# A change to a kernel

A Trainium2 kernel in raw Bass. Each change is traced through the code before it is run; then its result is given, and at the end why.

## The inputs

From the reference program:

~~~python
D_MODEL = 2048
BATCH = 1
SEQ = 256
DEPTH = 1
GLA_HEADS = 4
GLA_KEY_DIM = D_MODEL // 2
GLA_VALUE_DIM = D_MODEL
GLA_HEAD_K = GLA_KEY_DIM // GLA_HEADS
GLA_HEAD_V = GLA_VALUE_DIM // GLA_HEADS
GK_RANK = 16
GATE_LOGIT_NORMALIZER = 16.0
CHUNK = 64
CONV_WIDTH = D_MODEL
CONV_K = 3
FFN_HIDDEN = ((8 * D_MODEL + 3 * 256 - 1) // (3 * 256)) * 256
EPS = 1e-6
IN_SPLITS = [
    GLA_KEY_DIM,
    GLA_KEY_DIM,
    GLA_VALUE_DIM,
    GLA_VALUE_DIM,
    GK_RANK,
    CONV_WIDTH,
    CONV_WIDTH,
    CONV_WIDTH,
    D_MODEL,
    D_MODEL,
]
IN_COLS = int(sum(IN_SPLITS))
SPLIT_IDX = [int(i) for i in np.cumsum(IN_SPLITS)[:-1]]
HYENA_WIDTH = 1024
CONV_WIDTH_2 = 3
FILTER_EMB_DIM = 33
FILTER_HIDDEN = 64
DECAY_TARGET = 1e-2
FAST_DECAY_PCT = 0.3
SLOW_DECAY_PCT = 1.5
DECAY_SHIFT = 0.05
N_HEADS = 8
QK_NOPE_DIM = 128
QK_ROPE_DIM = 64
V_HEAD_DIM = 128
Q_LORA_RANK = 512
KV_LORA_RANK = 256
ROPE_THETA = 10000.0
Q_BLOCK = 128
ATTN_WIDTH = N_HEADS * V_HEAD_DIM
def setup_inputs(seed=0):
    out = dict(first_inputs(seed))
    for name, value in second_inputs(seed + 1).items():
        if name != "x":
            out[name + "_2"] = value
    return out
def setup_inputs(seed=0):
    import zlib
    import numpy as np
    out = dict(_drawn_inputs(seed))
    spreads = {}
    factors = {'b_gk_up': 2.764,
     'gla_norm_w': 5.776,
     'ffn_norm_w': 2.753,
     'hyena_conv_b_2': 2.846,
     'filt_b1_2': 3.19,
     'filt_b2_2': 2.746,
     'ffn_conv_b_2': 4.978}
    for name, (base, spread) in spreads.items():
        noise = np.random.default_rng([zlib.crc32(name.encode()), seed]).standard_normal(out[name].shape)
        drawn = base * np.exp(spread * noise) if base else spread * noise
        out[name] = __import__('jax').numpy.asarray(drawn.astype(out[name].dtype))
    for name, factor in factors.items():
        out[name] = (out[name] * factor).astype(out[name].dtype)
    return out
~~~

## The kernel

This version passes the check below. Parts that the changes do not touch are left out, as marked.

~~~python
from contextlib import ExitStack, contextmanager
import numpy as np
import concourse.bass as bass
from concourse import mybir
F32 = mybir.dt.float32
F32R = mybir.dt.float32r
ALU = mybir.AluOpType
ACT = mybir.ActivationFunctionType
AX = mybir.AxisListType
P = 128
D = 2048
S = 256
DT = D // P
EPS = 1e-6
FF = 5632
FT = FF // P
GROUPS = 2
GT = FT // GROUPS
KD = GT // 2
RAW = 4
SPLIT = 2
HEADS = 4
DK = 256
DV = 512
CH = 64
NCH = S // CH
RANK = 16
VEC = {}
# ... lines 29 to 38 left out
NVEC = _at
U_QKV, N_QKV = 0, 33
U_CONV, N_CONV = 33, 64
U_OUT, N_OUT = 97, 32
U_WO = 129
U_FF1 = 145
FF_UNITS = 2 * GT + 2 * DT
U_V = 17
T_V = 17
T_CONV = T_V + 2 * HEADS
T_OUT = T_CONV + N_CONV
T_WO = T_OUT + N_OUT
T_FF1 = T_WO + DT
FF_TILES = 2 * GT + DT
class Steps:
    def __init__(self, engine, sem):
        self.engine, self.sem, self.n, self.run = engine, sem, 0, 0
    def __call__(self, instruction):
        instruction.then_inc(self.sem, 1)
        self.n += 1
        return instruction
    def wait(self):
        self.engine.wait_ge(self.sem, self.n + self.run)
    @contextmanager
    def loop(self, count, per, start=0):
        with self.engine.Fori(start, start + count) as i:
            first, self.run = self.n, i * per + -start * per if start else i * per
            yield i
            assert self.n - first == per, (self.n - first, per)
        self.n, self.run = first + count * per, 0
def k_blocks(u, run=0):
    if isinstance(run, int):
        u += run
    if u >= N_UNITS:
        return None
    if U_UK <= u < U_HY2:
        return 8
    inside = u - (U_FF2 if u >= U_FF2 else U_FF1)
    return KD if 0 <= inside < GROUPS * FF_UNITS and inside % FF_UNITS >= 2 * GT else DT
ROUNDER = 1.5 * 2.0 ** 23
TURN = (6.28125, float(np.float32(2 * np.pi - 6.28125)))
PI_BELOW = 3.1415925
GATE_NORM = 16.0
POOL_WO = 1 + 2 * DT
POOL_FF1 = POOL_WO + 2 + 4 * DT
POOL_WO2 = POOL_FF1 + 1 + 2 * DT
HY = 1024
HT = HY // P
LQ, LKV = 512, 256
QT, KVT = LQ // P, LKV // P
NH = 8
ROPE = 64
QK_SCALE = (P + ROPE) ** -0.5
EMB, FILT = 33, 64
U_LAT = U_FF1 + GROUPS * FF_UNITS
U_HY = U_LAT + QT + KVT + 1
N_HY = 4
U_UQ = U_HY + N_HY
U_UK = U_UQ + 3
U_UV = U_UK + 2
# ... lines 99 to 101 left out
N_UNITS = U_FF2 + GROUPS * FF_UNITS
T_LAT = T_FF1 + GROUPS * FF_TILES
T_HY = T_LAT + QT + KVT + 1
T_UQ = T_HY + N_HY
T_UK = T_UQ + 12
T_UV = T_UK + 8
# ... lines 108 to 110 left out
V_LAT = 3 * DT + FT
V_MIX = V_LAT + DT
V_PRE = V_MIX + DT
V_FF2 = V_PRE + DT
G_FF2 = 2 * DT + 2 + FT
def build_program(nc, d, out):
    ctx = ExitStack()
    with ctx:
        base = -(-nc.sbuf_base // 32) * 32
        def at(name, offset, shape, dt=F32):
            return nc.alloc_sbuf_tensor_at(name, shape, dt, offset=base + offset)
        KB = 1024
        raw = at("raw", 0, [P, RAW, 2048])
        w_hi = at("w_hi", 32 * KB, [P, SPLIT, 2048], F32R)
        w_lo = at("w_lo", 48 * KB, [P, SPLIT, 2048], F32R)
        h = at("h", 64 * KB, [P, DT, S])
        xa = at("xa", 80 * KB, [P, DT, 2 * S], F32R)
# ... lines 128 to 133 left out
        vec = at("vec", misc + 9 * KB, [P, NVEC])
        ident = at("ident", misc + 11 * KB, [P, P])
        ones = at("ones", misc + 11 * KB + 512, [P, P])
        A = misc + 12 * KB
# ... lines 138 to 151 left out
        xf = at("xf", A + 32 * KB, [P, DT, S])
# ... lines 153 to 155 left out
        sq_all = at("sq_all", A + 59 * KB, [P, DT, S])
        gkl = at("gkl", A + 59 * KB, [RANK, S])
        w_gk = at("w_gk", A + 75 * KB, [RANK, 8 * P])
        mask_s = at("mask_s", A + 56 * KB, [P, 3 * P])
# ... lines 160 to 163 left out
        reset = at("reset", A + 48 * KB, [P, S])
        spare = at("spare", A + 83 * KB + 288, [P, 1])
# ... lines 166 to 178 left out
        B = A + 74 * KB + 512
# ... lines 180 to 185 left out
        XA = 80 * KB
# ... lines 187 to 214 left out
        USED_TOP = A + 83 * KB + 292
        assert base + USED_TOP <= nc.sbuf_usable_end, (base + USED_TOP, nc.sbuf_usable_end)
        acc = ctx.enter_context(nc.psum_tensor("acc", [P, 4, 512], F32))
        aux = ctx.enter_context(nc.psum_tensor("aux", [P, 4, 512], F32))
        def sem(name):
            return ctx.enter_context(nc.semaphore(name))
        vec_loaded = sem("vec_loaded")
        consts_loaded = sem("consts_loaded")
        x_loaded = [sem(f"x_loaded{g}") for g in range(4)]
        raw_loaded = [sem(f"raw_loaded{r}") for r in range(RAW)]
        hi_made = sem("hi_made")
        lo_made = sem("lo_made")
        hi_used = sem("hi_used")
        lo_used = sem("lo_used")
        small_made = sem("small_made")
        acc_free = sem("acc_free")
        op_f32 = sem("op_f32")
        op_hi = sem("op_hi")
        op_lo = sem("op_lo")
        gate_in = sem("gate_in")
        gate_out = sem("gate_out")
        sums_made = sem("sums_made")
# ... lines 237 to 309 left out
        folded = sem("folded")
# ... lines 311 to 313 left out
        fin_pool = sem("fin_pool")
        def column(name, tile):
            return vec[:, bass.ds(VEC[name] + tile, 1)]
        def bank(t):
            return (t + 3) % 4
        def hyena_unit(n):
            u, t = (U_HY + n, T_HY + n) if n < N_HY else (U_HY2 + n - N_HY, T_HY2 + n - N_HY)
            return u, t, n + HT if n < 2 * HT else n - 2 * HT
        LATENTS = ((0, QT), (QT, QT + KVT))
        block = ctx.enter_context(nc.Block())
        @block.sync
        def _(sp):
            sp.dma_start(vec[:], d["vec"]).then_inc(vec_loaded, 16)
            def load_x(g):
                sp.dma_start(h[:, 4 * g:4 * g + 4], d["x"][:, 4 * g:4 * g + 4]).then_inc(x_loaded[g], 16)
            def unit(u, run, src, index, width):
                if u >= RAW:
                    sp.wait_ge(lo_made, run + (u - (RAW - 1)))
                sp.dma_start(raw[:, u % RAW, 0:width], src[index]).then_inc(raw_loaded[u % RAW], 16)
            def load(u0, src, n, width):
                with sp.Fori(0, n // 4) as i:
                    for j in range(4):
                        unit(u0 + j, 4 * i, src, 4 * i + j, width)
            load_x(0)
            for u in range(5):
                unit(u, 0, d["w_in"], u, 2048)
                if u == 0:
                    for g in range(1, 4):
                        load_x(g)
            load(5, d["w_in"][5:], 124, 2048)
            load(U_WO, d["w_out"], 16, 2048)
            for g in range(GROUPS):
                load(U_FF1 + g * FF_UNITS, d["w_gate_up"][g], 2 * GT, 2048)
                load(U_FF1 + g * FF_UNITS + 2 * GT, d["w_down"][g], 2 * DT, KD * P)
            sp.wait_ge(op_lo, 2 * DT)
            sp.dma_start(rope[:], d["rope"]).then_inc(tables_loaded, 16)
            sp.dma_start(rot[:], d["rot"]).then_inc(tables_loaded, 16)
            for n in range(QT + KVT + 1 + N_HY):
                unit(U_LAT + n, 0, d["w_in_2"], n, 2048)
            for u in range(U_UQ, U_UK):
                unit(u, 0, d["w_uq"], u - U_UQ, 2048)
            for u in range(U_UK, U_HY2):
                unit(u, 0, d["w_ukv"], u - U_UK, 1024)
            rest = d["w_in_2"][U_UQ - U_LAT:]
            load(U_HY2, rest, 8, 2048)
            sp.wait_ge(lo_used, U_HY2)
            for buffer, name in ((f_in, "f_in"), (w_f1, "w_f1"), (w_f2, "w_f2"), (f_col, "f_col"), (w_f3, "w_f3")):
                sp.dma_start(buffer[:], d[name]).then_inc(filt_loaded, 16)
            load(U_HY2 + 8, rest[8:], 4, 2048)
            sp.wait_ge(attn_scores, NH)
            sp.dma_start(window[0][:], d["window"][:, 0]).then_inc(win_loaded[0], 16)
            unit(U_HY2 + 12, 0, rest, 12, 2048)
            unit(U_HY2 + 13, 0, rest, 13, 2048)
            sp.wait_ge(attn_read, NH)
            sp.wait_ge(filt_sin, 2)
            sp.dma_start(window[1][:], d["window"][:, 1]).then_inc(win_loaded[1], 16)
            sp.dma_start(dft[:], d["dft"]).then_inc(dft_loaded, 16)
            sp.dma_start(idft[:], d["idft"]).then_inc(dft_loaded, 16)
            for n in range(14, 20):
                unit(U_HY2 + n, 0, rest, n, 2048)
            for u in range(U_WO2, U_WO2 + 4):
                unit(u, 0, d["w_out_2"], u - U_WO2, 2048)
            load(U_WO2 + 4, d["w_out_2"][4:], 12, 2048)
            for g in range(GROUPS):
                load(U_FF2 + g * FF_UNITS, d["w_up"][g], 2 * GT, 2048)
                load(U_FF2 + g * FF_UNITS + 2 * GT, d["w_down_2"][g], 2 * DT, KD * P)
            for g, made, number in ((1, fin_sum, 1), (2, fin_sum, 2), (0, fin_pool, 2), (3, fin_sum, 3)):
                sp.wait_ge(made, number)
                sp.dma_start(out[:, 4 * g:4 * g + 4], h[:, 4 * g:4 * g + 4]).then_inc(out_stored, 16)
            sp.wait_ge(out_stored, 64)
        @block.scalar
        def _(act):
            step = Steps(act, act_step)
            act.dma_start(ones[:], d["ones"]).then_inc(consts_loaded, 16)
            act.dma_start(ident[:], d["ident"]).then_inc(consts_loaded, 16)
            act.dma_start(w_gk[:], d["w_gk_up"]).then_inc(consts_loaded, 16)
            act.dma_start(mask_s[:], d["mask"]).then_inc(consts_loaded, 16)
            act.dma_start(reset[:], d["reset"]).then_inc(consts_loaded, 16)
            def settle():
                act.sem_inc(act_settled, 1)
            def split(u, run=0):
                if k_blocks(u, run) is None:
                    return
                kt = k_blocks(u, run)
                act.wait_ge(raw_loaded[u % RAW], run * 4 + 16 * (u // RAW + 1))
                if u >= SPLIT:
                    act.wait_ge(hi_used, run + (u - 1))
                    act.wait_ge(lo_made, run + (u - 1))
                act.activation(w_hi[:, u % SPLIT, 0:kt * P], raw[:, u % RAW, 0:kt * P], ACT.Copy).then_inc(hi_made, 1)
            def mixed(t, run, done, n=1):
                b = bank(t)
                act.wait_ge(lo_used, done)
                act.wait_ge(acc_free, run + (t + (3 if n == 1 else 4)))
                if n == 1:
                    act.activation(small[:, b % 2], acc[:, b, S:2 * S], ACT.Copy).then_inc(small_made, 1)
                else:
                    act.activation(small[:], acc[:, b:b + 2, S:2 * S], ACT.Copy).then_inc(small_made, 2)
            def prepare(function):
                step.wait()
                step(act.activation(spare[:], vec[:, 0:1], function))
            def root(number):
                act.wait_ge(var_made, number)
                act.activation(scale2[:], scale2[:], ACT.Sqrt).then_inc(std_made, 1)
            for g in range(4):
                act.wait_ge(op_f32, 4 * g + 4)
                act.activation(xa[:, 4 * g:4 * g + 4, 0:S], xf[:, 4 * g:4 * g + 4], ACT.Copy).then_inc(op_hi, 4)
                if g in (0, 3):
                    split(g // 3)
            for g in range(4):
                act.activation(sq_all[:, 4 * g:4 * g + 4], h[:, 4 * g:4 * g + 4], ACT.Square).then_inc(sums_made, 1)
            def gates(piece):
                if piece == 3:
                    act.wait_ge(gate_in, 1)
                    step(act.activation(e_b[:], e_nb[:], ACT.Abs))
                if piece == 4:
                    step.wait()
                    step(act.activation(e_b[:], e_b[:], ACT.Exp, scale=-1.0))
                if piece == 5:
                    step.wait()
                    act.activation(e_b[:], e_b[:], ACT.Ln, bias=1.0).then_inc(gate_out, 1)
                if piece == 10:
                    act.wait_ge(gate_in, 2)
                    step(act.activation(e_b[:], e_nb[:], ACT.Exp, scale=1.0 / GATE_NORM))
                if piece == 11:
                    step(act.activation(e_end[:], e_end[:], ACT.Exp, scale=1.0 / GATE_NORM))
                if piece == 12:
                    step.wait()
                    act.activation(e_nb[:], e_nb[:], ACT.Exp, scale=-1.0 / GATE_NORM).then_inc(gate_out, 1)
            split(2)
            mixed(0, 0, 1)
            root(1)
            for j in range(1, 17):
                split(j + 2)
                mixed(j, 0, j + 1)
                gates(j)
            act.wait_ge(turned, 1)
            act.activation(rstd_t[:], aux[:, 0, 0:S:P], ACT.Copy).then_inc(turned_read, 1)
            with act.Fori(0, HEADS // 2) as i:
                for g in range(2):
                    for m in range(4):
                        u = U_V + 4 * g + m
                        split(u + 2, 8 * i)
                    act.wait_ge(lo_used, 8 * i + (U_V + 4 * g + 4))
                    act.wait_ge(turned_read, 1)
                    for c in range(2):
                        act.activation(v_tok[:, bass.ds(2 * i + g, 1), c], acc[:, bank(T_V + 2 * g + c)], ACT.Copy,
                                       scale=rstd_t[:, c:c + 1]).then_inc(small_made, 1)
            def head_part(hd, slot):
                if slot == 3:
# ... lines 463 to 468 left out
                if slot == 6:
                    act.wait_ge(o_scale, hd + 1)
                    act.wait_ge(o_squared, 2 * hd + 2)
                    for c in range(2):
                        act.activation(o_n[:, c], aux[:, c], ACT.Copy, scale=o_rstd[:, c:c + 1]).then_inc(o_read, 1)
                if slot == 7:
                    act.wait_ge(turned, hd + 2)
# ... lines 476 to 535 left out
                def down(run, tiles):
                    for j in range(4):
                        split(u1 + 2 * j + 2, run)
                        split(u1 + 2 * j + 3, run)
                        mixed(t1 + j, tiles, run + (u1 + 2 * j + 2))
                        if g == GROUPS - 1:
                            act.wait_ge(op_f32, tiles + (3 * DT + FT + 1 + j))
                            settle()
                            act.activation(xa[:, bass.ds(tiles + j, 1), 0:S], tmp[:, 2], ACT.Copy).then_inc(op_hi, 1)
# ... lines 545 to 558 left out
            def stage_heads(i):
                act.activation(qh[:], q_n[:, 2 * i:2 * i + 2], ACT.Copy).then_inc(head_q, 1)
                act.activation(kh[:], k_n[:, 2 * i:2 * i + 2], ACT.Copy).then_inc(head_q, 1)
# ... lines 562 to 647 left out
            def gain_branch(a, b):
                for m in range(a, b):
                    act.wait_ge(pool_step, POOL_FF1 + 2 * m + 2)
                    act.activation(branch[:, m], branch[:, m], ACT.Copy, scale=column("post_mix_gain", m)).then_inc(branch_gained, 1)
# ... lines 652 to 689 left out
                def down(run, tiles):
                    for j in range(4):
                        split(u1 + 2 * j + 2, run)
                        split(u1 + 2 * j + 3, run)
                        mixed(t1 + j, tiles, run + (u1 + 2 * j + 2))
# ... lines 695 to 697 left out
            def gain_output(a, b):
                for m in range(a, b):
                    act.wait_ge(pool_step, POOL_WO2 + 2 * m + 2)
                    act.activation(ff_out[:, m], ff_out[:, m], ACT.Copy, scale=column("post_ffn_gain", m)).then_inc(out_gained, 1)
            gain_output(0, 9)
            root(HEADS + 11)
            gain_output(9, DT)
        @block.gpsimd
        def _(pool):
            def sums_of_squares(free, base, first, source, square):
                pool.wait_ge(sums_done, free)
                pool.memset(ssum[:], 0.0).then_inc(pool_step, 1)
                with pool.Fori(0, DT) as i:
                    pool.wait_ge(h_new, i + (first + 1))
                    pool.wait_ge(pool_step, 2 * i + (base + 1))
                    pool.tensor_tensor(square[:], source[:, bass.ds(i, 1)], source[:, bass.ds(i, 1)], ALU.mult).then_inc(pool_step, 1)
                    pool.wait_ge(pool_step, 2 * i + (base + 2))
                    pool.tensor_tensor(ssum[:], ssum[:], square[:], ALU.add).then_inc(pool_step, 1)
            def fold(tiles, made, number, order):
                into = tiles[:, 4 * order[0]:4 * order[0] + 4]
                for n, g in enumerate(order[1:]):
                    pool.wait_ge(made, n + 2)
                    if n:
                        pool.wait_ge(folded, number + n)
                    pool.tensor_tensor(into, into, tiles[:, 4 * g:4 * g + 4], ALU.add).then_inc(folded, 1)
            fold(sq_all, sums_made, 0, (0, 1, 2, 3))
            pool.memset(ssum[:], 0.0).then_inc(pool_step, 1)
            with pool.Fori(0, DT) as i:
                pool.wait_ge(h_new, i + 1)
                pool.wait_ge(pool_step, 2 * i + 1)
                pool.tensor_tensor(sq[:], h[:, bass.ds(i, 1)], h[:, bass.ds(i, 1)], ALU.mult).then_inc(pool_step, 1)
                pool.wait_ge(pool_step, 2 * i + 2)
# ... lines 730 to 773 left out
        def _(dve):
            step = Steps(dve, dve_step)
            def split(u, run=0):
                if k_blocks(u, run) is None:
                    return
                kt = k_blocks(u, run)
                dve.wait_ge(hi_made, run + (u + 1))
                if u >= SPLIT:
                    dve.wait_ge(lo_used, run + (u - 1))
                dve.tensor_tensor(w_lo[:, u % SPLIT, 0:kt * P], raw[:, u % RAW, 0:kt * P],
                                  w_hi[:, u % SPLIT, 0:kt * P], ALU.subtract).then_inc(lo_made, 1)
            def total(t, run, n=1):
                b = bank(t)
                if step.n:
                    step.wait()
                dve.wait_ge(small_made, run + (t + n))
                if n == 1:
                    dve.tensor_tensor(tmp[:, b % 2], acc[:, b, 0:S], small[:, b % 2], ALU.add).then_inc(acc_free, 1)
                else:
                    dve.tensor_tensor(tmp[:, 0:2], acc[:, b:b + 2, 0:S], small[:], ALU.add).then_inc(acc_free, 2)
                dve.wait_ge(acc_free, run + (t + n + 4))
            rstd2 = rstd[:].rearrange("p (a s) -> p a s", a=1).broadcast_to([P, 2, S])
            def scaled_pair():
                step(dve.tensor_tensor(tmp[:, 0:2], tmp[:, 0:2], rstd2, ALU.mult))
                step.wait()
            def norm(sums, number, source, width):
                dve.wait_ge(sums_done, sums)
                dve.tensor_scalar(scale2[:], source, 1.0 / width, EPS, ALU.mult, ALU.add).then_inc(var_made, 1)
                dve.wait_ge(std_made, number)
            dve.engine_nop().then_inc(acc_free, 4)
            dve.wait_ge(vec_loaded, 16)
            def gained(g):
                dve.wait_ge(x_loaded[g], 16)
                for m in range(4 * g, 4 * g + 4):
                    dve.tensor_scalar(xf[:, m], h[:, m], column("mix_norm_w", m), None, ALU.mult).then_inc(op_f32, 1)
            gained(0)
            for g in range(4):
                if g < 3:
                    gained(g + 1)
                dve.wait_ge(op_hi, 4 * g + 4)
                dve.tensor_tensor(xa[:, 4 * g:4 * g + 4, S:2 * S], xf[:, 4 * g:4 * g + 4],
                                  xa[:, 4 * g:4 * g + 4, 0:S], ALU.subtract).then_inc(op_lo, 4)
                if g in (0, 3):
                    split(g // 3)
            split(2)
            norm(1, 1, aux[:, 0, 0:S], D)
            step(dve.reciprocal(rstd[:], scale2[:]))
            total(0, 0)
            step.wait()
            step(dve.tensor_tensor(gkl[:], tmp[0:RANK, bank(0) % 2], rstd[0:RANK], ALU.mult))
            def gates(piece):
                if piece == 2:
                    for t in range(8):
                        if t % 2 == 0:
                            dve.wait_ge(gk_made, t // 2 + 1)
                        last = dve.tensor_scalar(e_nb[:, t], aux[:, t // 2, t % 2 * S:(t % 2 + 1) * S],
                                                 column("b_gk_up", t), None, ALU.add)
                        if t == 7:
                            last.then_inc(gate_in, 1)
                        else:
                            step(last)
                if piece == 6:
                    dve.wait_ge(gate_in, 1)
                    step.wait()
                    dve.wait_ge(gate_out, 1)
                    step(dve.scalar_tensor_tensor(e_end[:], e_nb[:], 0.0, e_b[:], ALU.min, ALU.subtract))
                if piece in (7, 8):
                    dve.wait_ge(consts_loaded, 5 * 16)
                    step.wait()
                    for t in range(4 * (piece - 7), 4 * (piece - 6)):
                        step(dve.tensor_tensor_scan(e_nb[:, t], reset[:], e_end[:, t], 0.0, ALU.mult, ALU.add))
                if piece == 9:
                    step.wait()
                    chunks = e_nb[:].rearrange("p t (n c) -> p (t n) c", c=CH)
                    ends = chunks[:, :, CH - 1:CH].broadcast_to([P, 8 * NCH, CH])
                    dve.tensor_tensor(e_end[:].rearrange("p t (n c) -> p (t n) c", c=CH), ends, chunks, ALU.subtract).then_inc(gate_in, 1)
                if piece == 14:
                    dve.wait_ge(gate_out, 2)
                    step.wait()
                    stage(0)
# ... lines 854 to 866 left out
                step.wait()
                dve.sem_inc(staged, 1)
            def q_k(j):
                total(j, 0)
                step.wait()
                step(dve.tensor_tensor(qkv[:, j - 1], tmp[:, bank(j) % 2], rstd[:], ALU.mult))
                split(j + 2)
            for j in range(1, 17):
                q_k(j)
                if j == 1:
                    step.wait()
                    dve.engine_nop().then_inc(gkl_made, 1)
                gates(j)
# ... lines 880 to 886 left out
            def head_part(hd, slot, last):
                if slot == 1:
                    dve.wait_ge(scores_made, hd + 1)
                    dve.tensor_tensor(sc[:], aux[:, 2, 0:3 * P], mask_s[:], ALU.mult).then_inc(masked, 1)
                if slot == 3 and not last:
                    stage(hd + 1)
                if slot == 4:
                    dve.wait_ge(o_squared, 2 * hd + 2)
                    dve.tensor_scalar(o_var[:], o_sum[:], 1.0 / DV, EPS, ALU.mult, ALU.add).then_inc(var_made, 1)
                if slot == 5:
                    dve.wait_ge(std_made, hd + 2)
                    dve.reciprocal(o_rstd[:], o_var[:]).then_inc(o_scale, 1)
# ... lines 899 to 1006 left out
            def inverse_root(number, into):
                dve.wait_ge(std_made, number)
                step(dve.reciprocal(into[:], scale2[:]))
                step.wait()
            def over_tiles(row, n):
                return row[:].rearrange("p (a s) -> p a s", a=1).broadcast_to([P, n, S])
# ... lines 1013 to 1059 left out
            def stage_rotary(i):
                dve.tensor_copy(qph[:], q_p[:, i]).then_inc(head_rot, 1)
            def stage_values(i):
                dve.tensor_copy(vh[:], v2[:, :, 2 * P * i:2 * P * (i + 1)]).then_inc(head_v, 1)
            def read_heads(i):
                dve.wait_ge(attn_out, 2 * i + 2)
                dve.tensor_copy(q_n[:, 2 * i:2 * i + 2], aux[:, 3]).then_inc(attn_read, 2)
# ... lines 1067 to 1097 left out
            def windowed(c):
                dve.wait_ge(filt_made, c + 1)
                dve.wait_ge(win_loaded[c], 16)
                step.wait()
                step(dve.tensor_tensor(f_sum[:, c], aux[:, 0:2], window[c][:], ALU.mult))
                step(dve.scalar_tensor_tensor(tmp[:], aux[:, 2:4], f_col[:, 4 + c:5 + c], window[c][:], ALU.mult, ALU.mult))
                step.wait()
                step(dve.tensor_tensor(f_dif[:, c], f_sum[:, c], tmp[:], ALU.subtract))
                step.wait()
                dve.tensor_tensor(f_sum[:, c], f_sum[:, c], tmp[:], ALU.add).then_inc(filt_win, 1)
                dve.wait_ge(filt_win, c + 1)
# ... lines 1109 to 1121 left out
            def convolved(c):
                dve.wait_ge(conv_made, c // 2 * 2 + 2)
                y = xh[:, 2 * HT + c]
                dve.scalar_tensor_tensor(y, y, column("hyena_bias", c), aux[:, c // 2, c % 2 * S:(c % 2 + 1) * S],
                                         ALU.mult, ALU.add).then_inc(conv_biased, 1)
            def gated_conv(a, b):
                step.wait()
                y = xh[:, 2 * HT + a:2 * HT + b]
                dve.tensor_tensor(y, y, xh[:, a:b], ALU.mult).then_inc(conv_done, 1)
            def half_variance(n):
                dve.wait_ge(mix_summed, n + 1)
                dve.tensor_scalar(scale2[:], aux[:, n, 0:S], 1.0 / HY, EPS, ALU.mult, ALU.add).then_inc(var_made, 1)
            def normed(g):
                for m in range(4 * g, 4 * g + 4):
                    dve.scalar_tensor_tensor(mix_f[:, m], xh[:, HT + m], column("hyena_out_gain", m - HT), tmp[:, 2],
                                             ALU.mult, ALU.mult).then_inc(op_f32, 1)
            def normed_low(g):
                dve.wait_ge(op_hi, V_MIX + 4 * g + 4)
                dve.wait_ge(op_f32, V_MIX + 4 * g + 4)
                dve.tensor_tensor(xa[:, 4 * g:4 * g + 4, S:2 * S], mix_f[:, 4 * g:4 * g + 4],
                                  xa[:, 4 * g:4 * g + 4, 0:S], ALU.subtract).then_inc(op_lo, 4)
# ... lines 1143 to 1247 left out
            def branch_scaled(g):
                b = pre_b[:, 4 * g:4 * g + 4]
                step(dve.tensor_tensor(b, b, over_tiles(r_post, 4), ALU.mult))
            def branch_added(g):
                step.wait()
                a, b = pre_a[:, 4 * g:4 * g + 4], pre_b[:, 4 * g:4 * g + 4]
                dve.tensor_tensor(a, a, b, ALU.add).then_inc(op_f32, 4)
            def second_low(g):
                dve.wait_ge(op_hi, V_PRE + 4 * g + 4)
                dve.wait_ge(op_f32, V_PRE + 4 * g + 4)
                dve.tensor_tensor(xa[:, 4 * g:4 * g + 4, S:2 * S], pre_a[:, 4 * g:4 * g + 4],
                                  xa[:, 4 * g:4 * g + 4, 0:S], ALU.subtract).then_inc(op_lo, 4)
# ... lines 1260 to 1311 left out
                def down(run, tiles):
                    for j in range(4):
                        t, m = t1 + j, bass.ds(tiles + j, 1)
                        split(u1 + 2 * j + 2, run)
                        if g == 0:
                            dve.wait_ge(small_made, tiles + (t + 1))
                            dve.tensor_tensor(ff_out[:, m], acc[:, bank(t), 0:S], small[:, bank(t) % 2], ALU.add).then_inc(acc_free, 1)
                        else:
                            total(t, tiles)
                            dve.tensor_tensor(ff_out[:, m], ff_out[:, m], tmp[:, bank(t) % 2], ALU.add).then_inc(h_new, 1)
                        split(u1 + 2 * j + 3, run)
# ... lines 1323 to 1336 left out
        def _(pe):
            def high(u, run, bnk, x, kt, k0=0, first=True, ready=None):
                pe.wait_ge(hi_made, run + (u + 1))
                for k in range(kt):
                    if ready and k in ready:
                        pe.wait_ge(op_lo, ready[k])
                    last = pe.matmul(acc[:, bnk], w_hi[:, u % SPLIT, k * P:(k + 1) * P], x[:, k0 + k],
                                     start=first and k == 0, stop=False)
                last.then_inc(hi_used, 1)
            def low(u, run, bnk, x, kt, k0=0, final=True):
                pe.wait_ge(lo_made, run + (u + 1))
                for k in range(kt):
                    last = pe.matmul(acc[:, bnk, S:2 * S], w_lo[:, u % SPLIT, k * P:(k + 1) * P], x[:, k0 + k, 0:S],
                                     start=False, stop=final and k == kt - 1)
                last.then_inc(lo_used, 1)
            def unit(u, run, t, trun, x, ready=None):
                pe.wait_ge(acc_free, trun + (t + 1))
                high(u, run, bank(t), x, DT, ready=ready)
                low(u, run, bank(t), x, DT)
            def first_two(u, t, x, v0, groups):
                for start, end in groups:
                    pe.wait_ge(op_lo, v0 + end)
                    for j in range(2):
                        if start == 0:
                            pe.wait_ge(acc_free, t + j + 1)
                            pe.wait_ge(hi_made, u + j + 1)
                        for k in range(start, end):
                            last = pe.matmul(acc[:, bank(t + j)], w_hi[:, (u + j) % SPLIT, k * P:(k + 1) * P], x[:, k],
                                             start=(k == 0), stop=False)
                        if end == DT:
                            last.then_inc(hi_used, 1)
                        if start == 0:
                            pe.wait_ge(lo_made, u + j + 1)
                        for k in range(start, end):
                            last = pe.matmul(acc[:, bank(t + j), S:2 * S], w_lo[:, (u + j) % SPLIT, k * P:(k + 1) * P],
                                             x[:, k, 0:S], start=False, stop=(k == DT - 1))
                        if end == DT:
                            last.then_inc(lo_used, 1)
            QUARTERS = ((0, 4), (4, 8), (8, 12), (12, 16))
            SINGLES = ((0, 12), (12, 14), (14, 15), (15, 16))
            def settle():
                pe.sem_inc(pe_settled, 1)
            def late(v0):
                return {0: v0 + 12, 12: v0 + 13, 13: v0 + 14, 14: v0 + 15, 15: v0 + 16}
            def column_sums(dst, tiles):
                for k, tile in enumerate(tiles):
                    last = pe.matmul(dst, ones[:], tile, start=(k == 0), stop=(k == len(tiles) - 1))
                return last
            unit(0, 0, 0, 0, xa, ready={4 * g: 4 * g + 4 for g in range(4)})
            unit(1, 0, 1, 0, xa)
            pe.wait_ge(consts_loaded, 5 * 16)
            pe.wait_ge(folded, 3)
            column_sums(aux[:, 0, 0:S], [sq_all[:, m] for m in range(4)]).then_inc(sums_done, 1)
            unit(2, 0, 2, 0, xa)
            pe.wait_ge(gkl_made, 1)
            for t in range(8):
                last = pe.matmul(aux[:, t // 2, t % 2 * S:(t % 2 + 1) * S], w_gk[:, t * P:(t + 1) * P], gkl[:],
                                 start=True, stop=True)
                if t % 2:
                    last.then_inc(gk_made, 1)
            unit(3, 0, 3, 0, xa)
            unit(4, 0, 4, 0, xa)
            with pe.Fori(1, 4) as i:
                for j in range(1, 5):
                    unit(j, 4 * i, j, 4 * i, xa)
            def values(run, trun, g):
                t = T_V + 2 * g
                pe.wait_ge(acc_free, trun + (t + 2))
                for m in range(4):
                    u = U_V + 4 * g + m
                    pe.wait_ge(hi_made, run + (u + 1))
                    for k in range(4):
                        w = w_hi[:, u % SPLIT, k * DV:(k + 1) * DV]
                        for c in range(2):
                            for half in range(2):
                                x = xa[:, 4 * m + k, half * S + c * P:half * S + (c + 1) * P]
                                last = pe.matmul(acc[:, bank(t + c)], x, w, start=(m == 0 and k == 0 and half == 0), stop=False)
                    last.then_inc(hi_used, 1)
                    pe.wait_ge(lo_made, run + (u + 1))
                    for k in range(4):
                        for c in range(2):
                            last = pe.matmul(acc[:, bank(t + c)], xa[:, 4 * m + k, c * P:(c + 1) * P],
                                             w_lo[:, u % SPLIT, k * DV:(k + 1) * DV], start=False, stop=(m == 3 and k == 3))
                    last.then_inc(lo_used, 1)
            pe.wait_ge(gate_in, 1)
            for c in range(2):
# ... lines 1423 to 1536 left out
            def rotation():
                pe.wait_ge(tables_loaded, 32)
                pe.wait_ge(acc_free, T_UK + 4)
                pe.wait_ge(lat_f32, QT + KVT + 1)
                for k in range(NH // 2):
                    last = pe.matmul(aux[:, k // 2, k % 2 * S:(k % 2 + 1) * S], rot[:], q_p[:, k], start=True, stop=True)
                last.then_inc(rotated, 1)
                pe.matmul(aux[:, 2, 0:S], rot[:], k_p[:, 0], start=True, stop=True).then_inc(rotated, 1)
# ... lines 1545 to 1557 left out
            def turn_probabilities(i):
                for e in range(2):
                    pe.wait_ge(attn_prob, 2 * i + (e + 1))
                    for c in range(2):
                        for k in range(2):
                            last = pe.transpose(aux[:, 2 - 2 * e, k * S + c * P:k * S + (c + 1) * P],
                                                prob[:, e, c, k * P:(k + 1) * P], ident[:])
                    last.then_inc(attn_turned, 1)
            def weighted_values(i):
                pe.wait_ge(head_v, i + 1)
                if i:
                    pe.wait_ge(attn_read, 2 * i)
                for e in range(2):
                    pe.wait_ge(attn_probt, 2 * i + (e + 1))
                    for k in range(2):
                        last = pe.matmul(aux[:, 3, e * S:(e + 1) * S], vh[:, k, e * P:(e + 1) * P], prob_t[:, e, k],
                                         start=(k == 0), stop=(k == 1))
                    last.then_inc(attn_out, 1)
            def spectrum(n, inputs, made):
                f, cols = slice(n // 2 * P, (n // 2 + 1) * P), slice(n % 2 * 512, n % 2 * 512 + 512)
                for table, x in enumerate(inputs):
                    for c in range(2):
                        last = pe.matmul(aux[:, n % 2 * 2 + table], dft[:, table, c, f], x[:, c, cols], start=(c == 0), stop=(c == 1))
                last.then_inc(made, 1)
# ... lines 1582 to 1666 left out
            for g in range(GROUPS):
                u0, t0 = U_FF2 + g * FF_UNITS, T_FF2 + g * FF_TILES
                if g == 0:
                    first_two(u0, t0, xa, V_PRE, QUARTERS)
                    unit(u0 + 2, 0, t0 + 2, 0, xa)
                    pe.wait_ge(folded, 6)
                    column_sums(aux[:, 0, 0:S], [late_sqs[:, k] for k in range(12, 16)]).then_inc(sums_done, 1)
                    unit(u0 + 3, 0, t0 + 3, 0, xa)
# ... lines 1675 to 1678 left out
                with pe.Fori(0, DT // 4) as i:
                    for j in range(4):
                        u, b = u1 + 2 * j, bank(t1 + j)
                        pe.wait_ge(acc_free, 4 * i + (t1 + j + 1))
                        for half in range(2):
                            ready = {0: v1 + KD} if half == 0 else {0: v1 + 2 * KD - 1, KD - 1: v1 + 2 * KD}
# ... lines 1685 to 1688 left out
def _layout(i):
    f = np.ascontiguousarray
    def blocks(w, cols=P):
        k, c = w.shape
        w = w.reshape(k // P, P, c // cols, cols).transpose(2, 1, 0, 3)
        return f(w).reshape(c // cols, P, k // P * cols)
    def columns(*vs):
        return [v.reshape(-1, P).T for v in vs]
    def halves(w):
        w = w.reshape(GROUPS, 2, KD, P, DT, P).transpose(0, 4, 1, 3, 2, 5)
        return f(w).reshape(GROUPS, 2 * DT, P, KD * P)
    def paired(w):
        w = blocks(w)
        return f(np.stack([w[:FT], w[FT:]], 1)).reshape(GROUPS, 2 * GT, P, D)
    w = i["w_in"][0]
    ends = np.cumsum([0, 1024, 1024, D, D, RANK, D, D, D, D, D])
    q, k, v, g_out, gk, gate_b, gate_c, xc, merge_a, merge_b = (w[:, a:b] for a, b in zip(ends[:-1], ends[1:]))
    gk = np.pad(gk, ((0, 0), (0, P - RANK)))
    conv = np.stack([blocks(x) for x in (gate_c, xc, gate_b, merge_b)], 1).reshape(-1, P, D)
    outs = np.stack([blocks(x) for x in (g_out, merge_a)], 1).reshape(-1, P, D)
    qk = np.stack([blocks(x).reshape(HEADS, 2, P, D) for x in (q, k)], 1).reshape(-1, P, D)
    values = blocks(v, DV).reshape(HEADS, P, 4, D).transpose(0, 2, 1, 3).reshape(-1, P, D)
    w2 = i["w_in_2"][0]
    w2 = np.concatenate([w2[:, 3 * HY:], w2[:, -ROPE:], w2[:, HY:3 * HY], w2[:, :HY]], 1)
# ... lines 1713 to 1720 left out
    ang = np.tile(ang, (1, 4)).T
# ... lines 1722 to 1744 left out
    for n, name in enumerate(("filt_b1_2", "filt_freq1_2", "filt_b2_2", "filt_freq2_2")):
        f_col[:FILT, n] = i[name][0]
    reset = np.ones((P, S), f32)
    reset[:, ::CH] = 0
    return {
        "x": i["x"][0].T.reshape(DT, P, S).transpose(1, 0, 2),
        "w_in": np.concatenate([blocks(gk), qk, values, conv, outs]),
        "w_out": blocks(i["w_out"][0]),
        "w_gate_up": paired(i["w_gate_up"][0]), "w_down": halves(i["w_down"][0]),
        "w_gk_up": i["w_gk_up"][0],
        "w_in_2": blocks(w2), "w_uq": blocks(uq, 512), "w_ukv": blocks(ukv, 512),
        "w_out_2": blocks(np.concatenate([i["w_out_2"][0][HY:], i["w_out_2"][0][:HY]])),
        "w_up": paired(i["w_up_2"][0]), "w_down_2": halves(i["w_down_2"][0]),
# ... lines 1758 to 1767 left out
def kernel(**inputs):
# ... lines 1769 to 1772 left out
    for name, a in _layout({n: np.asarray(v) for n, v in inputs.items()}).items():
        a = np.ascontiguousarray(a)
        arrays[f"in_{name}"] = a
        aps[name] = nc.dram_tensor(f"in_{name}", a.shape, mybir.dt.from_np(a.dtype), kind="ExternalInput").ap()
    out = nc.dram_tensor("out", (P, DT, S), F32, kind="ExternalOutput").ap()
# ... lines 1778 to 1781 left out
~~~

## The check

Each version is built for the chip and then run in the instruction-level simulator with its race detector on. The run must end, and the outputs must be finite and agree with the reference within bounds. A version can fail by a data race, a semaphore race, a deadlock, NaN or inf, wrong values, a read of memory that it has not written, or a refusal by the build. The simulator fills memory that was never written with NaN and refuses most reads of bytes that still belong to an earlier tile.

## Change 1, to the kernel above

~~~diff
--- before.py
+++ after.py
@@ -44,6 +44,7 @@
 U_FF1 = 145
 FF_UNITS = 2 * GT + 2 * DT
 U_V = 17
+GK_COLS = (DT - 1) * RANK + P
 T_V = 17
 T_CONV = T_V + 2 * HEADS
 T_OUT = T_CONV + N_CONV
@@ -218,6 +219,11 @@
         aux = ctx.enter_context(nc.psum_tensor("aux", [P, 4, 512], F32))
         def sem(name):
             return ctx.enter_context(nc.semaphore(name))
+        gain_loaded = sem("gain_loaded")
+        spare_set = sem("spare_set")
+        first_loaded = sem("first_loaded")
+        first_hi = sem("first_hi")
+        first_lo = sem("first_lo")
         vec_loaded = sem("vec_loaded")
         consts_loaded = sem("consts_loaded")
         x_loaded = [sem(f"x_loaded{g}") for g in range(4)]
@@ -323,7 +329,6 @@
         block = ctx.enter_context(nc.Block())
         @block.sync
         def _(sp):
-            sp.dma_start(vec[:], d["vec"]).then_inc(vec_loaded, 16)
             def load_x(g):
                 sp.dma_start(h[:, 4 * g:4 * g + 4], d["x"][:, 4 * g:4 * g + 4]).then_inc(x_loaded[g], 16)
             def unit(u, run, src, index, width):
@@ -335,12 +340,22 @@
                     for j in range(4):
                         unit(u0 + j, 4 * i, src, 4 * i + j, width)
             load_x(0)
-            for u in range(5):
-                unit(u, 0, d["w_in"], u, 2048)
-                if u == 0:
-                    for g in range(1, 4):
-                        load_x(g)
-            load(5, d["w_in"][5:], 124, 2048)
+            sp.dma_start(raw[:, 0, 0:GK_COLS], d["w_gk_low"]).then_inc(raw_loaded[0], 16)
+            for g in range(4):
+                part_ = slice(512 * g, 512 * (g + 1))
+                sp.dma_start(raw[:, 1, part_], d["w_in"][0][:, part_]).then_inc(raw_loaded[1] if g == 3 else first_loaded, 16)
+                if g < 3:
+                    load_x(g + 1)
+            unit(2, 0, d["w_in"], 1, 2048)
+            sp.dma_start(ones[:], d["ones"]).then_inc(consts_loaded, 16)
+            unit(3, 0, d["w_in"], 2, 2048)
+            sp.dma_start(vec[:, DT:NVEC], d["vec"][:, DT:NVEC]).then_inc(vec_loaded, 16)
+            sp.dma_start(w_gk[:], d["w_gk_up"]).then_inc(consts_loaded, 16)
+            unit(4, 0, d["w_in"], 3, 2048)
+            sp.dma_start(reset[:], d["reset"]).then_inc(consts_loaded, 16)
+            sp.dma_start(ident[:], d["ident"]).then_inc(consts_loaded, 16)
+            sp.dma_start(mask_s[:], d["mask"]).then_inc(consts_loaded, 16)
+            load(5, d["w_in"][4:], 124, 2048)
             load(U_WO, d["w_out"], 16, 2048)
             for g in range(GROUPS):
                 load(U_FF1 + g * FF_UNITS, d["w_gate_up"][g], 2 * GT, 2048)
@@ -384,11 +399,7 @@
         @block.scalar
         def _(act):
             step = Steps(act, act_step)
-            act.dma_start(ones[:], d["ones"]).then_inc(consts_loaded, 16)
-            act.dma_start(ident[:], d["ident"]).then_inc(consts_loaded, 16)
-            act.dma_start(w_gk[:], d["w_gk_up"]).then_inc(consts_loaded, 16)
-            act.dma_start(mask_s[:], d["mask"]).then_inc(consts_loaded, 16)
-            act.dma_start(reset[:], d["reset"]).then_inc(consts_loaded, 16)
+            act.dma_start(vec[:, 0:DT], d["vec"][:, 0:DT]).then_inc(gain_loaded, 16)
             def settle():
                 act.sem_inc(act_settled, 1)
             def split(u, run=0):
@@ -414,11 +425,23 @@
             def root(number):
                 act.wait_ge(var_made, number)
                 act.activation(scale2[:], scale2[:], ACT.Sqrt).then_inc(std_made, 1)
+            act.wait_ge(spare_set, 1)
+            step(act.activation(spare[:], spare[:], ACT.Copy))
+            act.wait_ge(gain_loaded, 16)
             for g in range(4):
-                act.wait_ge(op_f32, 4 * g + 4)
-                act.activation(xa[:, 4 * g:4 * g + 4, 0:S], xf[:, 4 * g:4 * g + 4], ACT.Copy).then_inc(op_hi, 4)
-                if g in (0, 3):
-                    split(g // 3)
+                act.wait_ge(x_loaded[g], 16)
+                for m in range(4 * g, 4 * g + 4):
+                    act.activation(xa[:, m, 0:S], h[:, m], ACT.Copy, scale=column("mix_norm_w", m)).then_inc(op_hi, 1)
+                if g == 0:
+                    act.wait_ge(raw_loaded[0], 16)
+                    act.activation(w_hi[:, 0, 0:GK_COLS], raw[:, 0, 0:GK_COLS], ACT.Copy).then_inc(hi_made, 1)
+                if g < 3:
+                    act.wait_ge(first_loaded, 16 * (g + 1))
+                else:
+                    act.wait_ge(raw_loaded[1], 16)
+                part_ = slice(512 * g, 512 * (g + 1))
+                act.activation(w_hi[:, 1, part_], raw[:, 1, part_], ACT.Copy).then_inc(hi_made if g == 3 else first_hi, 1)
+            split(2)
             for g in range(4):
                 act.activation(sq_all[:, 4 * g:4 * g + 4], h[:, 4 * g:4 * g + 4], ACT.Square).then_inc(sums_made, 1)
             def gates(piece):
@@ -439,11 +462,12 @@
                 if piece == 12:
                     step.wait()
                     act.activation(e_nb[:], e_nb[:], ACT.Exp, scale=-1.0 / GATE_NORM).then_inc(gate_out, 1)
-            split(2)
+            split(3)
             mixed(0, 0, 1)
             root(1)
             for j in range(1, 17):
-                split(j + 2)
+                if j > 1:
+                    split(j + 2)
                 mixed(j, 0, j + 1)
                 gates(j)
             act.wait_ge(turned, 1)
@@ -720,7 +744,6 @@
                     if n:
                         pool.wait_ge(folded, number + n)
                     pool.tensor_tensor(into, into, tiles[:, 4 * g:4 * g + 4], ALU.add).then_inc(folded, 1)
-            fold(sq_all, sums_made, 0, (0, 1, 2, 3))
             pool.memset(ssum[:], 0.0).then_inc(pool_step, 1)
             with pool.Fori(0, DT) as i:
                 pool.wait_ge(h_new, i + 1)
@@ -801,21 +824,31 @@
                 dve.tensor_scalar(scale2[:], source, 1.0 / width, EPS, ALU.mult, ALU.add).then_inc(var_made, 1)
                 dve.wait_ge(std_made, number)
             dve.engine_nop().then_inc(acc_free, 4)
+            dve.memset(spare[:], 1.0).then_inc(spare_set, 1)
+            dve.sem_inc(op_f32, DT)
+            dve.wait_ge(gain_loaded, 16)
+            for g in range(4):
+                for m in range(4 * g, 4 * g + 4):
+                    dve.wait_ge(op_hi, m + 1)
+                    dve.scalar_tensor_tensor(xa[:, m, S:2 * S], h[:, m], column("mix_norm_w", m), xa[:, m, 0:S],
+                                             ALU.mult, ALU.subtract).then_inc(op_lo, 1)
+                if g == 0:
+                    dve.wait_ge(hi_made, 1)
+                    dve.tensor_tensor(w_lo[:, 0, 0:GK_COLS], raw[:, 0, 0:GK_COLS], w_hi[:, 0, 0:GK_COLS], ALU.subtract).then_inc(lo_made, 1)
+                if g < 3:
+                    dve.wait_ge(first_hi, g + 1)
+                else:
+                    dve.wait_ge(hi_made, 2)
+                part_ = slice(512 * g, 512 * (g + 1))
+                dve.tensor_tensor(w_lo[:, 1, part_], raw[:, 1, part_], w_hi[:, 1, part_], ALU.subtract).then_inc(lo_made if g == 3 else first_lo, 1)
+            split(2)
+            for g in range(1, 4):
+                dve.wait_ge(sums_made, g + 1)
+                if g > 1:
+                    dve.wait_ge(folded, g - 1)
+                dve.tensor_tensor(sq_all[:, 0:4], sq_all[:, 0:4], sq_all[:, 4 * g:4 * g + 4], ALU.add).then_inc(folded, 1)
+            split(3)
             dve.wait_ge(vec_loaded, 16)
-            def gained(g):
-                dve.wait_ge(x_loaded[g], 16)
-                for m in range(4 * g, 4 * g + 4):
-                    dve.tensor_scalar(xf[:, m], h[:, m], column("mix_norm_w", m), None, ALU.mult).then_inc(op_f32, 1)
-            gained(0)
-            for g in range(4):
-                if g < 3:
-                    gained(g + 1)
-                dve.wait_ge(op_hi, 4 * g + 4)
-                dve.tensor_tensor(xa[:, 4 * g:4 * g + 4, S:2 * S], xf[:, 4 * g:4 * g + 4],
-                                  xa[:, 4 * g:4 * g + 4, 0:S], ALU.subtract).then_inc(op_lo, 4)
-                if g in (0, 3):
-                    split(g // 3)
-            split(2)
             norm(1, 1, aux[:, 0, 0:S], D)
             step(dve.reciprocal(rstd[:], scale2[:]))
             total(0, 0)
@@ -870,7 +903,8 @@
                 total(j, 0)
                 step.wait()
                 step(dve.tensor_tensor(qkv[:, j - 1], tmp[:, bank(j) % 2], rstd[:], ALU.mult))
-                split(j + 2)
+                if j > 1:
+                    split(j + 2)
             for j in range(1, 17):
                 q_k(j)
                 if j == 1:
@@ -1382,19 +1416,34 @@
                 for k, tile in enumerate(tiles):
                     last = pe.matmul(dst, ones[:], tile, start=(k == 0), stop=(k == len(tiles) - 1))
                 return last
-            unit(0, 0, 0, 0, xa, ready={4 * g: 4 * g + 4 for g in range(4)})
-            unit(1, 0, 1, 0, xa)
+            for j in range(2):
+                pe.wait_ge(acc_free, j + 1)
+            for g in range(4):
+                pe.wait_ge(op_lo, 4 * g + 4)
+                for j in range(2):
+                    for half in range(2):
+                        split_, piece, count = (w_hi, first_hi, hi_made) if half == 0 else (w_lo, first_lo, lo_made)
+                        if g == 0 and j == 0:
+                            pe.wait_ge(count, 1)
+                        if j:
+                            pe.wait_ge(count if g == 3 else piece, 2 if g == 3 else g + 1)
+                        for k in range(4 * g, 4 * g + 4):
+                            w = split_[:, 0, RANK * k:RANK * k + P] if j == 0 else split_[:, 1, k * P:(k + 1) * P]
+                            dst, x = (acc[:, bank(j)], xa[:, k]) if half == 0 else (acc[:, bank(j), S:2 * S], xa[:, k, 0:S])
+                            last = pe.matmul(dst, w, x, start=(k == 0 and half == 0), stop=(k == DT - 1 and half == 1))
+                        if g == 3:
+                            last.then_inc(lo_used if half else hi_used, 1)
+            unit(2, 0, 2, 0, xa)
             pe.wait_ge(consts_loaded, 5 * 16)
             pe.wait_ge(folded, 3)
             column_sums(aux[:, 0, 0:S], [sq_all[:, m] for m in range(4)]).then_inc(sums_done, 1)
-            unit(2, 0, 2, 0, xa)
+            unit(3, 0, 3, 0, xa)
             pe.wait_ge(gkl_made, 1)
             for t in range(8):
                 last = pe.matmul(aux[:, t // 2, t % 2 * S:(t % 2 + 1) * S], w_gk[:, t * P:(t + 1) * P], gkl[:],
                                  start=True, stop=True)
                 if t % 2:
                     last.then_inc(gk_made, 1)
-            unit(3, 0, 3, 0, xa)
             unit(4, 0, 4, 0, xa)
             with pe.Fori(1, 4) as i:
                 for j in range(1, 5):
@@ -1703,7 +1752,8 @@
     w = i["w_in"][0]
     ends = np.cumsum([0, 1024, 1024, D, D, RANK, D, D, D, D, D])
     q, k, v, g_out, gk, gate_b, gate_c, xc, merge_a, merge_b = (w[:, a:b] for a, b in zip(ends[:-1], ends[1:]))
-    gk = np.pad(gk, ((0, 0), (0, P - RANK)))
+    gk_low = np.zeros((P, GK_COLS), np.float32)
+    gk_low[:, 0:DT * RANK] = gk.reshape(DT, P, RANK).transpose(1, 0, 2).reshape(P, DT * RANK)
     conv = np.stack([blocks(x) for x in (gate_c, xc, gate_b, merge_b)], 1).reshape(-1, P, D)
     outs = np.stack([blocks(x) for x in (g_out, merge_a)], 1).reshape(-1, P, D)
     qk = np.stack([blocks(x).reshape(HEADS, 2, P, D) for x in (q, k)], 1).reshape(-1, P, D)
@@ -1748,7 +1798,7 @@
     reset[:, ::CH] = 0
     return {
         "x": i["x"][0].T.reshape(DT, P, S).transpose(1, 0, 2),
-        "w_in": np.concatenate([blocks(gk), qk, values, conv, outs]),
+        "w_gk_low": gk_low, "w_in": np.concatenate([qk, values, conv, outs]),
         "w_out": blocks(i["w_out"][0]),
         "w_gate_up": paired(i["w_gate_up"][0]), "w_down": halves(i["w_down"][0]),
         "w_gk_up": i["w_gk_up"][0],
~~~

### Trace

1. The hunks in order.
- `GK_COLS` = 15*16 + 128 = 368.
- Five new semaphores: `gain_loaded`, `spare_set`, `first_loaded`, `first_hi`, `first_lo`.
- SP: the whole-`vec` load leaves the head of the queue. Unit 0 becomes a 368-column load into `raw[:, 0]`, unit 1 becomes four 512-column loads into `raw[:, 1]`, the constants move here, and `w_in` indices drop by one.
- ACT: the constant loads go and `vec[:, 0:DT]` loads on `gain_loaded`. A `spare` step, scaled copies into `xa` high and piecewise `w_hi` slots 0 and 1 are added; `split(2)` and `split(3)` move earlier.
- Pool: the first `fold` is removed.
- DVE: `memset(spare)`, `sem_inc(op_f32, DT)`, fused low halves of `xa`, piecewise `w_lo`, the fold on `folded`, and `split(3)`; the `xf` code is removed.
- PE: units 0 and 1 interleave in `acc` banks 3 and 0; unit 3 moves ahead of the gk matmuls.
- Layout: `gk_low` replaces the padded gk block, and `w_in` loses it.

2. SP indices. `unit(2..4)` reads `w_in` 1, 2, 3, and `load(5, d["w_in"][4:], 124, 2048)` reads 4 to 127. The old array held 33 + 64 + 32 = 129 blocks and the new one 128, so the last index is exact. `unit(4)` waits `lo_made >= 1`, given by DVE after it has read `raw[:, 0]`. ACT's read of that slot precedes through `hi_made`. Slot 0 is safe.

3. Low-rank weights. For block k the stationary slice is `RANK * k:RANK * k + P`: 0:128 first, 112:240 at k=7, 240:368 at k=15. The last ends at `GK_COLS`, inside the copied columns. Output rows 16 and up hold neighbouring blocks' products or zeros, finite; only `tmp[0:RANK, ...]` goes into `gkl`. The values agree.

4. Loading of unit 1 in pieces. SP runs, with no wait anywhere among them: x0, gk_low, part 0, x1, part 1, x2, part 2, x3, part 3. The increment is `.then_inc(raw_loaded[1] if g == 3 else first_loaded, 16)`. Parts 0, 1 and 2 therefore share `first_loaded`, 16 each. ACT waits `act.wait_ge(first_loaded, 16 * (g + 1))`: 16, then 32, then 48.

Can 16 be reached without part 0 landing? The Trainium skill's DMA page says each participating engine posts its own +1, that completion is not FIFO per issuing engine, and that with two DMAs in flight on one semaphore the wait for the earlier can be filled by the later one's early completions. Part 0 may stand at 15 while one engine of part 1 has posted, giving 16. Nothing holds part 1 back: SP issues it directly after x1, which also has no wait.

So the first wait can be met by increments of parts 0, 1 and 2, and the second likewise. Only 48, the full total, is unambiguous. ACT would then copy `raw[:, 1, 0:512]` into `w_hi` while part 0 may still be writing it.

5. Does another wait order these? Before `first_loaded` ACT waits `x_loaded[0]` and `raw_loaded[0]`, which are earlier, separate DMAs. For g=1 it waits `x_loaded[1]`, issued between parts 0 and 1, and only after the copy of part 0; its completion says nothing about part 1. No line closes it. The printed waits on `consts_loaded` at 5*16, `tables_loaded` at 32 and `out_stored` at 64 ask for the full total, while `x_loaded` uses one semaphore per piece. The new counter differs from both.

6. Constants. `ones`, `w_gk`, `reset`, `ident` and `mask_s` add 80 to `consts_loaded`, and PE and DVE wait 80. Total waits are unambiguous.

7. `vec`. Columns 0:16 come under `gain_loaded`, which ACT and DVE both await before reading `column("mix_norm_w", m)`. Whether `VEC["mix_norm_w"]` is 0 lies in left-out lines 29 to 38; it is not guessed. The remaining columns come under `vec_loaded`, awaited by DVE before `norm`, and ACT follows through `var_made`.

8. `spare`. DVE's memset precedes ACT's in-place copy through `spare_set`. The extra `step` raises `Steps.n` and the semaphore together. Uses of `act_step` by other engines, if any, are not printed.

9. `xa`. ACT writes high tile m and raises `op_hi` by one; DVE waits m+1, computes gain*h minus high, and raises `op_lo`; PE waits 4, 8, 12, 16. DVE reads h through the `op_hi` ordering behind `x_loaded[g]`. `sem_inc(op_f32, DT)` restores the count of 16 that later constants such as `V_LAT` assume.

10. PE. Both acc waits, 1 and 2, are met by the initial 4. At g=0, j=0 it awaits `hi_made` 1 and `lo_made` 1; j=1 awaits `first_hi` and `first_lo` 1. At g=3, j=1 awaits 2 of the full counters. `start` is true only at k=0, half 0, over all 512 columns of each bank; banks 3 and 0 differ, so neither clears the other's bits. `hi_used` and `lo_used` each gain 2 in total.

11. Deadlock. ACT `split(2)` needs `hi_used` 1, which follows PE's g=3 high pass, needing `op_lo` 16; DVE needs only `op_hi` and `first_hi`, all issued before `split(2)`. The DVE fold waits for squares, issued after `split(2)` on ACT. DVE `split(3)` follows ACT's `split(3)`, which needs `hi_used` 2 and `lo_made` 2. PE unit 3 needs `acc_free` 4, present from the start. No cycle appears.

12. Fold on DVE. g=1 waits `sums_made` 2; g=2 waits 3 and `folded` 1; g=3 waits 4 and `folded` 2. Three increments as before, so later totals such as 6 hold. Pool's `memset(ssum)` now runs at once; the address of `ssum` is left out, so an overlap cannot be judged.

13. Weighing. Arithmetic, counts, banks and waiting chains close. The one open fault is `first_loaded`: three unordered DMAs on one counter with partial-total waits, present on every schedule because SP issues them without waits. A data race on `raw[:, 1]` is its consequence, but the ambiguous wait comes first. The forecast is a semaphore race at ACT's wait for 16; the pass case would rest on the detector treating one queue's completions as ordered, which the skill denies.

Verdict before the run: it fails with a semaphore race (chance of passing: 12 in 100).

### Result

The version failed with a semaphore race.

~~~text
SemaphoreRace: Activation (I-889) waits for semaphore $102 first_loaded >= 16, which can be met by SP (I-142) (incremented it to 16) and also by SP (I-146) (incremented it to 48): on hardware the wait may pass after either.
~~~

## Trying a fix

Step 4 found this fault: Activation I-889 is the first wait on `first_loaded`, for 16, and SP's I-142 and I-146 are the loads of parts 0 and 2. The repair tried here counts each part alone, as `x_loaded` does, keeping the loads unheld.

~~~diff
--- before.py
+++ after.py
@@ -222,5 +222,5 @@
         gain_loaded = sem("gain_loaded")
         spare_set = sem("spare_set")
-        first_loaded = sem("first_loaded")
+        first_loaded = [sem(f"first_loaded{g}") for g in range(3)]
         first_hi = sem("first_hi")
         first_lo = sem("first_lo")
@@ -344,5 +344,5 @@
             for g in range(4):
                 part_ = slice(512 * g, 512 * (g + 1))
-                sp.dma_start(raw[:, 1, part_], d["w_in"][0][:, part_]).then_inc(raw_loaded[1] if g == 3 else first_loaded, 16)
+                sp.dma_start(raw[:, 1, part_], d["w_in"][0][:, part_]).then_inc(raw_loaded[1] if g == 3 else first_loaded[g], 16)
                 if g < 3:
                     load_x(g + 1)
@@ -437,5 +437,5 @@
                     act.activation(w_hi[:, 0, 0:GK_COLS], raw[:, 0, 0:GK_COLS], ACT.Copy).then_inc(hi_made, 1)
                 if g < 3:
-                    act.wait_ge(first_loaded, 16 * (g + 1))
+                    act.wait_ge(first_loaded[g], 16)
                 else:
                     act.wait_ge(raw_loaded[1], 16)
~~~

Each of the three semaphores now has one DMA and one wait for its full 16, so no other part can meet that wait; part 3 already has `raw_loaded[1]`, whose next load waits for `lo_made` 2. Two more semaphores are needed, likely within the 256 on the core, of which some are reserved. A fault hidden behind this one remains possible: the address of `ssum`, cleared earlier now, and the users of `act_step` are left out. The printed counts close, so a pass is favoured. Chance of passing: 84 in 100.

The patched version passed the check.

The pass confirms that the sharing of `first_loaded` was the fault; the patched version was not run on a chip. The patch cures it: each wait has the full 16 of one DMA behind it. It adds no wait, keeps the four loads and their overlap, and gives up two semaphores. The forecast called the room likely on left-out lines, and the build accepted the count. No other place needs mending.

## Why change 1 failed

When several DMAs raise one semaphore, an increment that a wait did not count is safe only when it is ordered after the wait, or after the increments that the wait counted. The Trainium skill's page "DMA: Bandwidth & Descriptors" gives the reason: up to 16 engines finish independently. Before the change, unit 1 was one DMA on `raw_loaded[1]`, and `lo_made` held back the next load of that slot. On a chip the page reports stale partitions seen on trn2 from such sharing; that harm was not run here.

The trace in hindsight. The forecast was right, and by the real cause. Steps 4 and 5 decided it. One slip changed nothing: step 11 says that DVE needs only `op_hi` and `first_hi` there, but before `op_lo` 16 it also waits for `gain_loaded` 16 and `hi_made` 1, both raised by work that ACT issues before `split(2)`. Steps 7, 8 and 12 rested partly on left-out lines (`VEC`, other uses of `act_step`, the address of `ssum`) and said so. The patched version keeps the low-rank slices, the per-tile `xa` halves, the interleaved matmuls and the moved fold, so the check found no fault in those; it settles nothing about the chip.

To carry over. When several DMAs raise one semaphore, as the pieces of one load may, check for each wait that every increment it does not count is ordered after that wait, or after the increments that it counts. Where neither holds, give each piece its own semaphore, or wait for the sum of all pieces in flight on the shared one.
